# A change to a kernel

A Trainium2 kernel in raw Bass. Each change is traced through the code before it is run; then its result is given, and at the end why.

## The inputs

From the reference program:

~~~python
D_MODEL = 1024
BATCH = 1
SEQ = 512
DEPTH = 2
CTX_LEN = 256
GRID_W = 64
HEAD_DIM = 64
N_GROUPS = 4
GROUP_HEADS = D_MODEL // (N_GROUPS * HEAD_DIM)
GW = GROUP_HEADS * HEAD_DIM
D_MIX = N_GROUPS * GW
DIFF_HALF = HEAD_DIM // 2
Q_BLOCK = 128
ROPE_BASE = 10000.0
DECAY_LORA = 64
ICLR_LORA = 64
GATE_LORA = 128
RWKV_GN_EPS = 64e-5
RWKV_COLS = 3 * GW + 2 * DECAY_LORA + 2 * ICLR_LORA + GATE_LORA
GDN_CONV = 3
GDN_CHUNK = 64
GDN_COLS = 4 * GW + 4 * GROUP_HEADS
WIN_H = 8
WIN_W = 16
ATTN_COLS = 3 * GW
IN_COLS = ATTN_COLS + RWKV_COLS + GDN_COLS + ATTN_COLS
PEER_HEADS = 8
PEER_KEYS = 128
PEER_EXPERTS = PEER_KEYS * PEER_KEYS
PEER_QDIM = 256
PEER_HALF = PEER_QDIM // 2
PEER_TOPK = 16
PEER_BLOCK = 128
DN_ALPHA = (2 * DEPTH) ** 0.25
DN_BETA = (8 * DEPTH) ** -0.25
LN_EPS = 1e-5
kernel_name = 'hybrid_diffusion_parallel_groups_peer'
F32 = jnp.float32
~~~

The reference program's inputs, by name, type and shape:

~~~text
x: float32 [1, 512, 1024]
c: float32 [1, 1024]
ctx: float32 [1, 256, 1024]
c_ctx: float32 [1024]
w_ada: float32 [2, 1024, 6144]
b_ada: float32 [2, 6144]
w_in: float32 [2, 1024, 3728]
w_out: float32 [2, 1024, 1024]
ln_mix_g: float32 [2, 1024]
ln_mix_b: float32 [2, 1024]
ln_ffn_g: float32 [2, 1024]
ln_ffn_b: float32 [2, 1024]
diff_lam: float32 [2, 4, 32]
diff_norm_g: float32 [2, 64]
rwkv_mu: float32 [2, 2, 1152]
rwkv_w0: float32 [2, 2, 256]
rwkv_w2: float32 [2, 2, 64, 256]
rwkv_a0: float32 [2, 2, 256]
rwkv_a2: float32 [2, 2, 64, 256]
rwkv_g2: float32 [2, 128, 256]
rwkv_kk: float32 [2, 256]
rwkv_ka: float32 [2, 256]
rwkv_rk: float32 [2, 4, 64]
rwkv_ln_g: float32 [2, 256]
rwkv_ln_b: float32 [2, 256]
gdn_conv: float32 [2, 3, 768]
gdn_a_log: float32 [2, 2, 4]
gdn_dt_bias: float32 [2, 2, 4]
gdn_norm_g: float32 [2, 64]
nat_rpb: float32 [2, 4, 15, 31]
peer_wq: float32 [2, 1024, 2048]
peer_keys: float32 [2, 8, 2, 128, 128]
peer_u: float32 [2, 16384, 1024]
peer_v: float32 [2, 16384, 1024]
~~~

## The kernel

This version passes the check below. Parts that the changes do not touch are left out, as marked.

~~~python
from contextlib import ExitStack, contextmanager
import numpy as np
import concourse.bass as bass
import concourse.mybir as mybir
F32 = mybir.dt.float32
U32 = mybir.dt.uint32
ALU = mybir.AluOpType
ACT = mybir.ActivationFunctionType
X = mybir.AxisListType.X
P = 128
D = 1024
SEQ = 512
CTX = 256
TOK = CTX + SEQ
TILES = TOK // P
# ... lines 16 to 18 left out
HD = 64
HEADS = 4
GW = HEADS * HD
# ... lines 22 to 36 left out
C = 64
# ... lines 38 to 40 left out
PH, PK, TOPK = 8, 128, 16
EXPERTS = PK * PK
SLOTS = PH * TOPK
# ... lines 44 to 49 left out
def constants():
# ... lines 51 to 65 left out
    rope = np.zeros((2, TOK, HD), np.float32)
# ... lines 67 to 74 left out
    c["k_rope"] = np.ascontiguousarray(rope.reshape(2, TILES, P, HD).transpose(1, 2, 0, 3))
# ... lines 76 to 92 left out
def stage(nc, *names, pool_dmas=False):
    with ExitStack() as es:
        sems = [es.enter_context(nc.semaphore(n)) for n in names]
# ... lines 96 to 144 left out
def ada_stage(nc, t, s, consts):
    rounds = 2
    with ExitStack() as es:
# ... lines 148 to 152 left out
        ps = es.enter_context(psum(nc, 0, "ada_ps", [P, rounds, 512]))
        with stage(nc, "cond_in", "zeroed", "bias_in", "silu_done", "round_done", "row_done", "rows_out", "w0_in", "w1_in") as \
# ... lines 155 to 177 left out
            def _(act):
                act.wait_ge(zeroed, 1)
                act.wait_ge(cond_in, 16)
                act.activation(cond[:, :, 0:2], cc[:], ACT.Silu).then_inc(silu_done, 1)
# ... lines 182 to 197 left out
def attention_stages(nc, l, t, s, consts):
    with ExitStack() as es:
        sb = lambda n, sh: es.enter_context(sbuf(nc, l, n, sh))
        b = {"qA": sb("at_qA", [P, 2, TOK]), "kA": sb("at_kA", [P, 2, TOK]), "qD": sb("at_qD", [P, 2, TOK]),
             "kD": sb("at_kD", [P, 2, TOK]), "vA": sb("at_vA", [P, TILES, GW]), "vD": sb("at_vD", [P, TILES, GW]),
             "lam": sb("at_lam", [P, 8]), "g": sb("at_g", [P, HD])}
        qk_stage(nc, l, t, s, b, consts)
        attend_stage(nc, l, t, s, b, consts)
def qk_stage(nc, l, t, s, b, consts):
    with ExitStack() as es:
        sb = lambda n, sh: es.enter_context(sbuf(nc, l, "qk_" + n, sh))
        a, d, tab, rot, t2 = [[sb(f"{n}{u}", sh) for u in range(2)]
                              for n, sh in (("a", [P, 512]), ("d", [P, 512]), ("tab", [P, 2, HD]), ("rot", [P, 512]), ("t2", [P, 512]))]
        lv, pr, lam = sb("lv", [P, 4, 32]), sb("lv_prod", [P, 2, 32]), b["lam"]
        ps = es.enter_context(psum(nc, l, "qk_ps", [P, 2, 2, 4, P]))
# ... lines 213 to 215 left out
        with stage(nc, "in0", "in1", "v_in", "lv_in", "rot_ready", "tr_done", "copied", "dots_ready", "exps_ready", "dve_step") as \
# ... lines 217 to 219 left out
            def _(sp):
                for i in range(TILES):
# ... lines 222 to 230 left out
                for v, col in (("vA", COL_A), ("vD", COL_D)):
                    for first, last in ((0, CTX_TILES), (CTX_TILES, TILES)):
# ... lines 233 to 236 left out
            def _(v):
                link = chained(v, dve_step)
                for i in range(TILES):
# ... lines 240 to 257 left out
            def _(pe):
                for i in range(TILES):
# ... lines 260 to 271 left out
            def _(act):
                for i in range(TILES):
                    cols = slice(i * P, (i + 1) * P)
                    for n, (bank, q, k) in enumerate(((1, "qD", "kD"), (0, "qA", "kA"))):
                        act.wait_ge(tr_done, 2 * i + n + 1)
                        act.activation(b[q][:, :, cols], ps[:, i % 2, bank, 0:2], ACT.Copy, scale=HD ** -0.5 if q == "qD" else 1.0).then_inc(copied, 1)
                        act.activation(b[k][:, :, cols], ps[:, i % 2, bank, 2:4], ACT.Copy).then_inc(copied, 1)
                act.wait_ge(dots_ready, 1)
                act.activation(lam[:, 4:6], lam[:, 2:4], ACT.Exp).then_inc(exps_ready, 1)
def attend_stage(nc, l, t, s, b, consts):
    tiles = list(range(CTX_TILES, TILES)) + (list(range(CTX_TILES)) if l + 1 < DEPTH else [])
# ... lines 283 to 290 left out
    with ExitStack() as es:
        sb = lambda n, sh: es.enter_context(sbuf(nc, l, "at_" + n, sh))
        eA, eD = [[sb(f"{n}{u}", sh) for u in range(2)] for n, sh in (("eA", [P, 2, TOK]), ("eD", [P, TOK]))]
        pA, pD = [[sb(f"{n}{u}", [P, TOK]) for u in range(2)] for n in ("pA", "pD")]
        ptA, ptD = [[sb(f"{n}{u}", [P, TILES, P]) for u in range(2)] for n in ("ptA", "ptD")]
        sA, sD = [[sb(f"{n}{u}", [P, 4, 2]) for u in range(2)] for n in ("sA", "sD")]
        bias = [sb(f"bias{u}", [P, HEADS, SEQ]) for u in range(2)]
        o, sq, r = sb("o", [P, TILES, 2, GW]), sb("sq", [P, TILES, GW]), sb("r", [P, 3, TILES * HEADS])
# ... lines 299 to 301 left out
        ps = es.enter_context(psum(nc, l, "at_ps", [P, 8, 512]))
# ... lines 303 to 305 left out
        TURN, OUT = 6, 7
        with stage(nc, "scoreA_done", "scoreD_done", "expA_done", "expD_done", "maxA_ready", "maxD_ready", "probsA_ready", "probsD_ready", "bias0_in", "bias1_in",
# ... lines 308 to 369 left out
            def _(pe):
                def score_A(x):
# ... lines 372 to 374 left out
                    for c0 in range(0, keys_of(x), 512):
                        c1 = min(keys_of(x), c0 + 512)
                        for u in range(2):
                            at = 64 * (h % 2) + 32 * u
                            mm = pe.matmul(slotsA[:, u, c0:c1], b["qA"][at:at + 32, h // 2, i * P:(i + 1) * P], b["kA"][at:at + 32, h // 2, c0:c1], start=True, stop=True)
                            if c1 == keys_of(x):
                                mm.then_inc(scoreA_done, 1)
                def score_D(x):
                    i, h = pairs[x]
                    at = 64 * (h % 2)
                    if x:
                        pe.wait_ge(expD_done, x)
                    for c0 in range(0, keys_of(x), 512):
                        c1 = min(keys_of(x), c0 + 512)
                        mm = pe.matmul(slotD[:, c0:c1], b["qD"][at:at + 64, h // 2, i * P:(i + 1) * P], b["kD"][at:at + 64, h // 2, c0:c1], start=True, stop=True)
                    mm.then_inc(scoreD_done, 1)
                def turn(x, g, k):
# ... lines 392 to 396 left out
                    for kt in range(first, end):
                        tr = pe.transpose(ps[:, TURN, (kt - first) * P:(kt - first + 1) * P], (pA, pD)[g][x % 2][:, kt * P:(kt + 1) * P], consts["ident"][:])
                    tr.then_inc(turned, 1)
                def weigh(x, g):
# ... lines 401 to 406 left out
                    for kt in range(nk):
                        mm = pe.matmul(ps[:, OUT, g * GW + h * HD:g * GW + (h + 1) * HD], pt[:, kt, :], v[:, kt, h * HD:(h + 1) * HD], start=(kt == 0), stop=(kt == nk - 1))
# ... lines 409 to 445 left out
            def _(act):
# ... lines 447 to 459 left out
                def keep_turned(x, g):
                    if x >= 2:
                        act.wait_ge(av_done, 2 * (x - 2) + g + 1)
                    for k, (first, end) in enumerate(groups_of(x)):
                        act.wait_ge(turned, turn_at[(x, g, k)] + 1)
                        act.activation((ptA, ptD)[g][x % 2][:, first:end].rearrange("p k n -> p (k n)"), ps[:, TURN, 0:(end - first) * P], ACT.Copy).then_inc(pt_ready, 1)
# ... lines 466 to 481 left out
            def _(v):
# ... lines 483 to 524 left out
                def squares(m):
# ... lines 526 to 529 left out
                    link(v.tensor_reduce(r[:, 2, cols], sq[:, first:end].rearrange("p n (h e) -> p (n h) e", e=HD), X, ALU.add))
                    v.tensor_scalar(r[:, 0, cols], r[:, 2, cols], 1.0 / HD, NORM_EPS, ALU.mult, ALU.add).then_inc(sq_ready, 1)
                def normed(m):
                    first, end = BATCHES[m]
                    cols = slice(first * HEADS, end * HEADS)
                    heads = lambda x: x.rearrange("p n (h e) -> p n h e", e=HD)
                    v.wait_ge(root_done, m + 1)
                    link(v.reciprocal(r[:, 2, cols], r[:, 1, cols]))
                    link(v.tensor_tensor(heads(sq[:, first:end]), heads(o[:, first:end, 0]),
                                         r[:, 2, cols].rearrange("p (n h) -> p n h", h=HEADS).unsqueeze(3).to_broadcast([P, end - first, HEADS, HD]), ALU.mult))
                    v.tensor_tensor(o[:, first:end, 0].rearrange("p n (h e) -> p n h e", e=HD), heads(sq[:, first:end]),
                                    b["g"][:].unsqueeze(1).unsqueeze(1).to_broadcast([P, end - first, HEADS, HD]), ALU.mult).then_inc(o_ready, 1)
                for x in range(NX + 2):
                    if x >= 2 and x % HEADS == 1:
                        keep_out((x - 2) // HEADS)
                        if x == HEADS * BATCHES[0][1] + 1:
                            squares(0)
                    if x < NX:
                        max_A(x)
                    if 1 <= x <= NX:
                        probs_D(x - 1)
                    if x < NX:
                        max_D(x)
                        probs_A(x)
                    if x == 0 and later:
                        v.wait_ge(ab_in, 16 * (1 + 4 * DEPTH))
                        for m, (ll, a) in enumerate(later):
                            if a in (1, 4):
                                link(v.tensor_scalar(arow[:, m], arow[:, m], 1.0, None, ALU.add))
                    if x == HEADS * BATCHES[0][1] + 2:
                        normed(0)
                squares(1)
                normed(1)
def head_bc(x):
    return x.unsqueeze(2).to_broadcast(list(x.shape) + [HD])
def by_head(x):
    return x.rearrange("p (h e) -> p h e", e=HD)
def heads_of(x):
# ... lines 568 to 574 stand in the diff
    if l + 1 == DEPTH and i < CTX_TILES:
        for a, b in UNREAD:
            if a <= first < b:
                first = min(b, end)
            if a < end <= b:
                end = max(a, first)
    return first - col, end - col
def projection_order():
    jobs = [("norm", i, h) for i in range(2) for h in range(2)]
    load = 0
    for tiles in ((0, 1), (2, 3), (4, 5)):
        for n in range(len(SCAN_CHUNKS)):
            jobs += [("scan", i, n, load) for i in tiles]
            if tiles == (0, 1) and n < 4:
                jobs += [("norm", 2 + n, h) for h in range(2)]
            load += 1
    for n in range(len(ATTN_CHUNKS)):
        jobs += [("attn", i, n, load) for i in range(TILES)]
        load += 1
    return jobs, load
def inflow_stage(nc, l, t, s, consts):
    W, V = RWKV_COLS, GDN_QKV
    ND = 2 * HEADS
    NO = 3
    jobs, n_loads = projection_order()
    chunk_of = lambda job: (SCAN_CHUNKS if job[0] == "scan" else ATTN_CHUNKS)[job[2]]
    products = [r for r, job in enumerate(jobs) if job[0] != "norm"]
    order_of = {r: n for n, r in enumerate(products)}
    last_of = {jobs[r][3]: r for r in products}
    load_chunk = {jobs[r][3]: chunk_of(jobs[r]) for r in products}
    norm_job = {job[1:]: r for r, job in enumerate(jobs) if job[0] == "norm"}
    def needed(i):
        last = 1 if i < CTX_TILES else min(i + 1, TILES - 1)
        return max(order_of[r] for r in products if jobs[r][0] == "scan" and jobs[r][1] <= last)
    with ExitStack() as es:
        sb = lambda n, sh: es.enter_context(sbuf(nc, l, "pp_" + n, sh))
        uT, w = sb("uT", [P, KT, TOK]), [sb(f"win{u}", [P, KT, WCHUNK]) for u in range(2)]
        o = [sb(f"pout{u}", [P, WCHUNK]) for u in range(NO)]
        h, mod = [sb(f"h{u}", [P, D]) for u in range(2)], sb("mod", [P, 2, D])
        stats, mv = [sb(f"stats{u}", [P, 2, 6]) for u in range(2)], [sb(f"mv{u}", [P, 8]) for u in range(2)]
        mu, w2, a2, g2 = sb("mu", [P, 3, W]), sb("w2", [P, 2, GW]), sb("a2", [P, 2, GW]), sb("g2", [P, GW])
        w0, a0, kk_g, ka_g, rk_g = sb("w0", [P, 2 * GW]), sb("a0", [P, 2 * GW]), sb("kkg", [P, GW]), sb("kag", [P, GW]), sb("rkg", [P, GW])
        raw, f, fp, fn = sb("raw", [P, W]), sb("f", [P, W]), sb("fp", [P, W]), sb("fn", [P, W])
        low, lowT = sb("low", [P, 2, P]), sb("lowT", [P, 3, P])
        wr, ar, sg, ex, av = [sb(n, [P, 2, GW]) for n in ("wr", "ar", "sg", "ex", "av")]
# ... lines 620 to 631 stand in the diff
        over_dir = lambda x: x.unsqueeze(1).to_broadcast([P, 2, GW])
        quantity = lambda o, d, n: o[:, d, :, n].rearrange("p b a e -> p a b e")
        x, neg, ax, u8, den, z, z2, acc, top, g, gap, beta, egc, egap, bg = [x8[:, k, :] for k in range(15)]
        names = ["h0_in", "h1_in", "mod_in", "mod_free", "var_ready", "std_ready", "u_ready", "ring_done", "ring_kept", "w0_in", "w1_in", "gone0", "gone1", "gone2",
                 "zeroed", "params_in", "mid", "alog_ready", "tile_in", "tile_gone",
                 "f_ready", "low_ready", "low_done", "lowT_ready", "raw_done", "raw_ready", "gates_ready", "g_copied", "sums_done", "ex_ready", "exps_ready",
                 "sq_ready", "root_ready", "dve_step", "out_ready", "stored", "abs_ready", "exp_ready", "g_ready", "gsums_done", "conv_ready", "qkv_ready",
                 "gate_ready", "beta_ready", "gsq_ready", "groot_ready", "dec_ready", "gexps_ready", "gout_ready"]
        with stage(nc, *names, pool_dmas=True) as (block, *sems):
            (h0_in, h1_in, mod_in, mod_free, var_ready, std_ready, u_ready, ring_done, ring_kept, w0_in, w1_in, gone0, gone1, gone2,
             zeroed, params_in, mid, alog_ready, tile_in, tile_gone,
             f_ready, low_ready, low_done, lowT_ready, raw_done, raw_ready, gates_ready, g_copied, sums_done, ex_ready, exps_ready,
             sq_ready, root_ready, dve_step, out_ready, stored, abs_ready, exp_ready, g_ready, gsums_done, conv_ready, qkv_ready,
             gate_ready, beta_ready, gsq_ready, groot_ready, dec_ready, gexps_ready, gout_ready) = sems
            h_in, w_in, gone = (h0_in, h1_in), (w0_in, w1_in), (gone0, gone1, gone2)
            @block.sync
            def _(sp):
                wv = t["w_in"][l].rearrange("(k p) n -> p k n", p=P)
                def load_h(i):
                    if i >= 2:
                        sp.wait_ge(ring_done, norm_job[(i - 2, 1)] + 1)
                    sp.dma_start(h[i % 2][:], s["h"][i]).then_inc(h_in[i % 2], 16)
                def load_mod(i):
                    if i:
                        sp.wait_ge(mod_free, i)
# ... lines 657 to 675 left out
                sp.wait_ge(zeroed, 2)
                for d in range(2):
                    for dst, src in ((w2, "rwkv_w2"), (a2, "rwkv_a2")):
                        loads.append((dst[d * LORA:(d + 1) * LORA, d, :], t[src][l, d]))
                for dst, src in loads:
                    sp.dma_start(dst, src).then_inc(params_in, 16)
                for n in range(2, n_loads):
                    load_weights(n)
                    if n in (2, 3):
                        load_h(n + 2)
                for i in range(TILES):
                    sp.wait_ge(tile_gone, i + 1)
            @block.gpsimd
            def _(pool):
                pool.memset(w2[:], 0.0).then_inc(zeroed, 1)
                pool.memset(a2[:], 0.0).then_inc(zeroed, 1)
                def store_chunks(dst, src, i, back):
                    for d, tile in ((0, i), (1, back)):
                        for half in range(2):
                            pool.dma_start(dst[tile, half, d].rearrange("b t q a e -> t b (q a e)"),
                                           src[half * C:(half + 1) * C, d].rearrange("t b q a e -> t b (q a e)")).then_inc(stored, 16)
                for i in range(TILES):
                    back = (i + 4) % TILES + CTX_TILES
                    pool.wait_ge(dec_ready, i + 1)
                    for d, tile in ((0, i), (1, back)):
                        for half in range(2):
# ... lines 702 to 714 stand in the diff
                    pool.sem_inc(tile_gone, 1)
            @block.tensor
            def _(pe):
                def turn(r):
                    i, half = jobs[r][1:]
                    pe.wait_ge(u_ready, i + 1)
                    for k in range(4):
                        kk_ = 4 * half + k
                        tr = pe.transpose(ps[:, RING_AT + r % 4, k * P:(k + 1) * P], h[i % 2][:, kk_ * P:(kk_ + 1) * P], consts["ident"][:])
                    tr.then_inc(ring_done, 1)
                def product(r):
                    i, n, load = jobs[r][1:]
                    lo, hi = read_columns(l, i, *chunk_of(jobs[r]))
                    pe.wait_ge(w_in[load % 2], 16 * (load // 2 + 1))
                    pe.wait_ge(ring_kept, norm_job[(i, 1)] + 1)
                    for k in range(KT):
                        mm = pe.matmul(ps[:, RING_AT + r % 4, lo:hi], uT[:, k, i * P:(i + 1) * P], w[load % 2][:, k, lo:hi], start=(k == 0), stop=(k == KT - 1))
                    mm.then_inc(ring_done, 1)
                def turn_low(i):
                    pe.wait_ge(low_ready, 2 * i + 2)
                    if i:
                        pe.wait_ge(g_copied, i)
                    for n, src in enumerate((low[:, 0], f[:, 3 * GW + P:3 * GW + 2 * P], low[:, 1])):
                        tr = pe.transpose(ps[:, TURN, n * P:(n + 1) * P], src, consts["ident"][:])
                    tr.then_inc(low_done, 1)
                def widen(i):
# ... lines 741 to 748 left out
                    pe.matmul(ps[:, TURN, 0:GW], lowT[:, 2], g2[:], start=True, stop=True).then_inc(raw_done, 1)
# ... lines 750 to 763 left out
                for r in range(len(jobs) + 8):
# ... lines 765 to 768 left out
                    for i, at in enumerate(PREP_AT):
                        if r == at + 2:
                            turn_low(i)
                        if r == at + 3:
                            widen(i)
                        if r == at + 4:
# ... lines 775 to 777 left out
            def _(act):
# ... lines 779 to 781 left out
                def keep(r):
                    act.wait_ge(ring_done, r + 1)
                    if jobs[r][0] == "norm":
                        i, half = jobs[r][1:]
                        act.activation(uT[:, 4 * half:4 * half + 4, i * P:(i + 1) * P], ps[:, RING_AT + r % 4].rearrange("p (k n) -> p k n", k=4), ACT.Copy).then_inc(ring_kept, 1)
# ... lines 787 to 791 left out
                        act.wait_ge(gone[m % NO], 16 * (m // NO))
                    act.activation(o[m % NO][:, lo:hi], ps[:, RING_AT + r % 4, lo:hi], ACT.Copy).then_inc(ring_kept, 1)
                    act.wait_ge(ring_kept, r + 1)
                    act.dma_start(s["p"][p_row(i):p_row(i) + P, col + lo:col + hi], o[m % NO][:, lo:hi]).then_inc(gone[m % NO], 16)
                def load_tile(i):
                    last = needed(i)
                    for k in range(NO):
                        act.wait_ge(gone[k], 16 * len([m for m in range(last + 1) if m % NO == k]))
                    if i:
                        act.wait_ge(beta_ready, i)
                        act.wait_ge(gate_ready, i)
                        act.wait_ge(conv_ready, i)
                    rows = lambda shift: slice(p_row(i) + shift, p_row(i) + shift + P)
                    for dst, src in ((raw, s["p"][rows(0), COL_B:COL_B + W]), (gf, s["p"][rows(0), COL_C:COL_C + GDN_COLS]),
                                     (fp, s["p"][rows(-1), COL_B:COL_B + W]), (fn, s["p"][rows(1), COL_B:COL_B + W]),
                                     (gfp, s["p"][rows(-1), COL_C:COL_C + V]), (gfn, s["p"][rows(1), COL_C:COL_C + V])):
                        act.dma_start(dst[:], src).then_inc(tile_in, 16)
                def squash(i):
                    act.wait_ge(tile_in, 96 * (i + 1))
                    act.wait_ge(abs_ready, i + 1)
                    act.activation(u8, ax, ACT.Exp, scale=-1.0).then_inc(exp_ready, 1)
                def lows(i):
                    act.wait_ge(f_ready, i + 1)
                    act.activation(low[:, 0], f[:, 3 * GW:3 * GW + P], ACT.Tanh).then_inc(low_ready, 1)
                    act.activation(low[:, 1], f[:, 3 * GW + 2 * P:3 * GW + 3 * P], ACT.Sigmoid).then_inc(low_ready, 1)
                    act.activation(beta, gf[:, 4 * GW + ND:4 * GW + 2 * ND], ACT.Sigmoid).then_inc(beta_ready, 1)
# ... lines 818 to 826 stand in the diff
                    act.wait_ge(raw_ready, 2 * i + 1)
                    act.activation(flat(sg), flat(wr), ACT.Sigmoid).then_inc(gates_ready, 1)
# ... lines 829 to 835 stand in the diff
                    act.activation(n8[:, 2, :], n8[:, 1, :], ACT.Sqrt).then_inc(groot_ready, 1)
                def decays(i):
                    act.wait_ge(dec_ready, i + 1)
                    act.activation(egc, cols[:, 0], ACT.Exp).then_inc(gexps_ready, 1)
                    act.activation(egap, gap, ACT.Exp).then_inc(gexps_ready, 1)
                    act.wait_ge(ex_ready, i + 1)
                    act.activation(flat(e_in), ps[:, RAW_W, :], ACT.Exp, scale=DECAY).then_inc(exps_ready, 1)
                    act.activation(flat(e_neg), ps[:, RAW_W, :], ACT.Exp, scale=-DECAY).then_inc(exps_ready, 1)
                    act.activation(flat(e_ex), flat(ex), ACT.Exp, scale=DECAY).then_inc(exps_ready, 1)
                    act.wait_ge(sums_done, 2 * i + 2)
                    act.activation(flat(dec), ps[:, RAW_A, :], ACT.Exp, scale=DECAY).then_inc(exps_ready, 1)
                root(0)
                root(1)
                for r in range(len(jobs) + 8):
                    for i in range(2, TILES):
                        if r == max(4, norm_job[(i - 2, 1)] + 2):
                            root(i)
                    for i, at in enumerate(PREP_AT):
                        if r == at + 2:
                            lows(i)
                        if r == at + 4:
                            sigmoids(i)
                        if r == at + 5:
                            decays(i)
# ... lines 860 to 866 stand in the diff
                        if r == at + 1:
# ... lines 868 to 874 stand in the diff
            @block.vector
            def _(v):
                link = chained(v, dve_step)
                def norm(i):
                    hh, m = h[i % 2], mv[i % 2]
                    v.wait_ge(h_in[i % 2], 16 * (i // 2 + 1))
                    ln_first(v, link, hh, stats[i % 2], m, var_ready)
                    v.wait_ge(mod_in, 16 * (1 + (i >= CTX_TILES)))
                    ln_last(v, link, hh[:], hh[:], m, std_ready, i + 1)
                    link(v.tensor_tensor(hh[:], hh[:], mod[:, 1, :], ALU.mult))
                    link(v.tensor_tensor(hh[:], hh[:], mod[:, 0, :], ALU.add))
                    v.sem_inc(u_ready, 1)
                    v.sem_inc(mod_free, 1)
                def prepare(i):
                    r, k, val = f[:, 0:GW], f[:, GW:2 * GW], f[:, 2 * GW:3 * GW]
                    v.wait_ge(tile_in, 96 * (i + 1))
                    link(v.tensor_tensor(x, gf[:, 4 * GW:4 * GW + ND], dtb[:], ALU.add))
                    link(v.tensor_scalar(neg, x, -1.0, None, ALU.mult))
                    v.tensor_tensor(ax, x, neg, ALU.max).then_inc(abs_ready, 1)
                    v.tensor_scalar(top, x, 0.0, None, ALU.max)
                    if i:
                        v.wait_ge(low_done, i)
                    v.tensor_tensor(f[:], raw[:], mu[:, 1], ALU.mult)
                    v.tensor_tensor(fp[:], fp[:], mu[:, 0], ALU.mult)
                    link(v.tensor_tensor(fn[:], fn[:], mu[:, 2], ALU.mult))
                    link(v.tensor_tensor(f[:], f[:], fp[:], ALU.add))
                    link(v.tensor_tensor(f[:], f[:], fn[:], ALU.add))
                    v.sem_inc(f_ready, 1)
                    v.tensor_tensor(qkv[:], gf[:, 0:V], cw[:, 1], ALU.mult)
# ... lines 904 to 909 left out
                    link(v.tensor_reduce(n4[:, 0, :], by_head(sq[:]), X, ALU.add))
                    v.tensor_scalar(n4[:, 1, :], n4[:, 0, :], NORM_EPS, None, ALU.add).then_inc(sq_ready, 1)
# ... lines 912 to 926 left out
                    v.wait_ge(raw_done, 3 * i + 2)
                    v.tensor_tensor(flat(ar), ps[:, RAW_A, :], a0[:], ALU.add).then_inc(raw_ready, 1)
                    v.wait_ge(qkv_ready, i + 1)
                    link(v.tensor_tensor(gsq[:], qkv[:, 0:2 * GW], qkv[:, 0:2 * GW], ALU.mult))
                    link(v.tensor_reduce(n8[:, 0, :], by_head(gsq[:]), X, ALU.add))
                    v.tensor_scalar(n8[:, 1, :], n8[:, 0, :], NORM_EPS, None, ALU.add).then_inc(gsq_ready, 1)
                    v.wait_ge(gsums_done, i + 1)
                    if i:
                        v.wait_ge(tile_gone, i)
                    link(v.tensor_copy(cols[:], ps[:, GSUMS, 0:2 * ND].rearrange("p (a n) -> p a n", a=2)))
                    for ww in range(2):
                        for b in range(2):
                            v.tensor_copy(cols_b[:, b].rearrange("p (d w a) -> p d w a", d=2, w=2)[:, :, ww, :],
                                          cols[:, ww].rearrange("p (d a b) -> p d a b", d=2, a=2)[:, :, :, b])
                    v.tensor_tensor(gap, cols[:, 1], cols[:, 0], ALU.subtract).then_inc(dec_ready, 1)
                    v.wait_ge(root_ready, i + 1)
                    link(v.reciprocal(n4[:, 3, :], n4[:, 2, :]))
                    link(v.tensor_tensor(by_head(kk[:]), by_head(kk[:]), head_bc(n4[:, 3, :]), ALU.mult))
                    v.wait_ge(sums_done, 2 * i + 1)
                    v.wait_ge(gates_ready, 2 * i + 2)
                    v.tensor_tensor(flat(ex), ps[:, RAW_W, :], flat(sg), ALU.subtract).then_inc(ex_ready, 1)
                    v.tensor_tensor(kka[:], av[:], over_dir(kk[:]), ALU.mult)
                    link(v.scalar_tensor_tensor(kd[:], av[:], -1.0, over_dir(ka_g[:]), ALU.add, ALU.mult))
                    link(v.scalar_tensor_tensor(kd[:], kd[:], 1.0, over_dir(k), ALU.add, ALU.mult))
                    v.tensor_tensor(rks[:, 0], r, rk_g[:], ALU.mult)
# ... lines 952 to 958 stand in the diff
                    for d in range(2):
                        v.tensor_tensor(quantity(out, d, 0), heads_of(e_ex[:, d]), heads_of(kk[:]), ALU.mult)
                        v.tensor_tensor(quantity(out, d, 1), heads_of(e_neg[:, d]), heads_of(kka[:, d]), ALU.mult)
                        v.tensor_tensor(quantity(out, d, 2), heads_of(e_neg[:, d]), heads_of(kd[:, d]), ALU.mult)
                        last = v.tensor_tensor(quantity(out, d, 3), heads_of(e_in[:, d]), heads_of(r), ALU.mult)
                    v.wait_ge(g_copied, i + 1)
                    link(last)
                    v.sem_inc(out_ready, 1)
                    v.wait_ge(groot_ready, i + 1)
                    link(v.reciprocal(n8[:, 3, :], n8[:, 2, :]))
                    link(v.tensor_scalar(n8[:, 3, 0:HEADS], n8[:, 3, 0:HEADS], HD ** -0.5, None, ALU.mult))
                    link(v.tensor_tensor(by_head(qkv[:, 0:2 * GW]), by_head(qkv[:, 0:2 * GW]), head_bc(n8[:, 3, :]), ALU.mult))
                    v.wait_ge(gexps_ready, 2 * i + 2)
                    v.wait_ge(beta_ready, i + 1)
                    link(v.tensor_tensor(bg, beta, egc, ALU.mult))
                    gq, gk, gval = [qkv[:, m * GW:(m + 1) * GW] for m in range(3)]
                    for d in range(2):
                        hs = slice(d * HEADS, (d + 1) * HEADS)
                        for n, (src, by) in enumerate(((gk, bg), (gk, beta), (gk, None), (gq, None), (gq, egc), (gk, egap), (gval, beta))):
                            if by is None:
                                last = v.tensor_copy(quantity(gout, d, n), heads_of(src))
                            else:
                                last = v.tensor_tensor(quantity(gout, d, n), heads_of(src), heads_bc(by[:, hs]), ALU.mult)
                    link(last)
                    v.wait_ge(gate_ready, i + 1)
                    v.sem_inc(gout_ready, 1)
                for i in range(TILES):
# ... lines 986 to 990 left out
                for i in range(TILES):
# ... lines 992 to 995 left out
def chunk_stage(nc, l, t, s, consts):
# ... lines 997 to 999 left out
    with ExitStack() as es:
        sb = lambda n, sh: es.enter_context(sbuf(nc, l, "ch_" + n, sh))
        near, joins, eye = sb("near", [P, 2, 2, C]), sb("joins", [P, 6, 2, C]), sb("eye", [P, C])
        nat = [[sb(f"nat{k}_{u}", [P, 2, NQ[k] + 1, 2, HD]) for u in range(SLOTS_IN)] for k in range(2)]
# ... lines 1004 to 1006 left out
        at = [sb(f"at{k}", [P, N4, C]) for k in range(2)]
# ... lines 1008 to 1015 left out
        st, rhs, nn = [[sb(f"{n}{k}", [P, N4, HD]) for k in range(2)] for n in ("st", "rhs", "nn")]
        oo = [sb(f"oo{u}", [P, 2, N4, HD]) for u in range(2)]
        ps = es.enter_context(psum(nc, l, "ch_ps", [P, 8, 2, N4, C]))
# ... lines 1019 to 1034 left out
        with stage(nc, *names, *[f"nat_in{u}" for u in range(SLOTS_IN)]) as (block, *sems):
# ... lines 1036 to 1040 left out
            rhs_ready, nn_ready, st_ready, stored = (rhs0_ready, rhs1_ready), (nn0_ready, nn1_ready), (st0_ready, st1_ready), (stored0, stored1)
# ... lines 1042 to 1048 left out
            def _(sp):
# ... lines 1050 to 1062 left out
                def store(c):
# ... lines 1064 to 1068 left out
                    for k in range(2):
                        for b in range(2):
                            for d, place in ((0, c), (1, back)):
                                sp.dma_start(s["scan"][k, d, place].rearrange("t (a b e) -> b t a e", a=2, b=2)[b],
                                             half(oo[n % 2], b)[:, k, 2 * d:2 * d + 2]).then_inc(stored[n % 2], 16)
# ... lines 1074 to 1084 left out
                for u in range(2):
                    sp.wait_ge(stored[u], 16 * 8 * (len(kept) // 2))
            @block.gpsimd
            def _(pool):
# ... lines 1089 to 1091 left out
                for c in range(CHUNKS):
                    for lev in range(6):
                        for k in range(2):
# ... lines 1095 to 1098 left out
                            pool.tensor_tensor(by_pair(m[k][c % 2][:, lev]), by_pair(at[k][:]), over_pairs(joins[:, lev]), ALU.mult).then_inc(m_ready, 1)
# ... lines 1100 to 1252 left out
            def _(act):
                def keep_turned(c, g):
# ... lines 1255 to 1257 left out
                    act.activation(tp[g][c % 3][:], ps[:, A_BANKS[(0, 2, 0, 2, 1)[g]], 0:len(PAIRS[g])], ACT.Copy).then_inc(t_copied, 1)
                def keep_xy(c, lev):
                    for k in range(2):
                        act.wait_ge(xy_done[k], STEPS * c + lev)
                        act.activation(xy[k][:], ps[:, B_BANK[k]], ACT.Copy).then_inc(xy_ready[k], 1)
# ... lines 1263 to 1274 left out
                def keep_right(c):
                    act.wait_ge(rhs_done, 2 * c + 1)
                    act.activation(rhs[0][:], ps[:, S_BANK[0], 0], ACT.Copy).then_inc(rhs_ready[0], 1)
                def keep_solution(c):
                    act.wait_ge(n_done, 2 * c + 1)
                    act.activation(nn[0][:], ps[:, S_BANK[0], 0], ACT.Copy, scale=-1.0).then_inc(nn_ready[0], 1)
                def keep_outputs(c):
                    if c in kept:
                        n = kept.index(c)
                        if n >= 2:
                            act.wait_ge(stored[n % 2], 16 * 8 * (n // 2))
                        act.wait_ge(o_done, n + 1)
                        act.activation(oo[n % 2][:], ps[:, O_BANK], ACT.Copy).then_inc(o_ready, 1)
# ... lines 1288 to 1316 left out
            def _(v):
# ... lines 1318 to 1333 left out
                def near_decayed(c):
# ... lines 1335 to 1337 left out
                    v.tensor_copy(at[0][:], ps[:, A_BANKS[1], 0]).then_inc(at0_ready, 1)
                    v.wait_ge(dd_ready, 2 * c + 1)
                    v.tensor_tensor(at[1][:], ps[:, A_BANKS[1], 1], dd_a[:], ALU.mult).then_inc(at1_ready, 1)
# ... lines 1341 to 1381 left out
                def state(c):
                    v.wait_ge(ds_done, 2 * c + 1)
                    link(v.tensor_tensor(st[0][:], st[0][:], ps[:, S_BANK[0], 0], ALU.add))
                    v.tensor_tensor(st[0][:], st[0][:], head_bc(dec_in[c % SLOTS_IN][:]), ALU.mult).then_inc(st_ready[0], 1)
                    v.wait_ge(dec_ready, c + 1)
                    v.wait_ge(ds_done, 2 * c + 2)
                    link(v.tensor_tensor(st[1][:], st[1][:], head_bc(dec1[c % 3][:]), ALU.mult))
# ... lines 1389 to 1428 left out
def outflow_stage(nc, l, t, s, b, w, w_in, wq, consts):
    tiles = list(range(l * CTX_TILES, TILES))
# ... lines 1431 to 1433 left out
    with ExitStack() as es:
        sb = lambda n, sh: es.enter_context(sbuf(nc, l, "mx_" + n, sh))
        lg, lb, gg, g, bb, gate = sb("lg", [P, GW]), sb("lb", [P, GW]), sb("gg", [P, HD]), sb("g", [P, D]), sb("b", [P, D]), sb("gate", [P, D])
# ... lines 1437 to 1440 left out
        ps = es.enter_context(psum(nc, l, "mx_ps", [P, 8, 512]))
        mix_bank = lambda j: (6, 0)[j % 2]
        mixed = lambda j: ps[:, mix_bank(j):mix_bank(j) + 2].rearrange("p a b -> p (a b)")
        names = ["wq_in", "once_in", "keys_in", "y0_in", "y1_in", "h0_in", "h1_in", "gate_in", "po_var", "po_root", "y_ready", "turn_done", "yT_ready", "mix_done", "mix_free", "z_var", "z_std",
                 "z_ready", "stored"]
        with stage(nc, *names, *ROUTE_SEMS) as (block, *sems):
            (wq_in, once_in, keys_in, y0_in, y1_in, h0_in, h1_in, gate_in, po_var, po_root, y_ready, turn_done, yT_ready, mix_done, mix_free, z_var, z_std,
             z_ready, stored, *rs) = sems
# ... lines 1449 to 1452 left out
            def _(sp):
                def load_y(j):
# ... lines 1455 to 1462 left out
                    sp.dma_start(rp[u][:], s["rwpost"][i]).then_inc(y_in[u], 16)
                    sp.dma_start(gp[u][:], s["gdpost"][i]).then_inc(y_in[u], 16)
                    for col in (0, 3 * GW):
                        sp.dma_start(y[u][:, col:col + GW], s["y"][i * P:(i + 1) * P, col:col + GW]).then_inc(y_in[u], 16)
                def load_h(j):
                    if j >= 2:
                        sp.wait_ge(stored, 16 * (j - 1))
# ... lines 1470 to 1476 left out
                def store(j):
                    sp.wait_ge(z_ready, j + 1)
                    sp.dma_start(s["h"][tiles[j]], z[j % 2][:]).then_inc(stored, 16)
# ... lines 1480 to 1499 left out
                sp.wait_ge(stored, 16 * NT)
# ... lines 1501 to 1538 left out
            def _(act):
# ... lines 1540 to 1545 left out
                def turned_y(j):
                    if j >= 2:
                        act.wait_ge(mix_done, j - 1)
                    for h in range(2):
                        act.wait_ge(turn_done, 2 * j + h + 1)
                        act.activation(yT[j % 2][:, 4 * h:4 * h + 4, :].rearrange("p k n -> p (k n)"), ps[:, 4 + h], ACT.Copy).then_inc(yT_ready, 1)
# ... lines 1552 to 1575 left out
            def _(v):
                link = chained(v, r["q"]["dve_step"])
                def po_first(j):
# ... lines 1579 to 1583 left out
                    link(v.tensor_reduce(q[:, 0, 0:HEADS], by_head(yb), X, ALU.add))
                    link(v.tensor_scalar(q[:, 0, 0:HEADS], q[:, 0, 0:HEADS], 1.0 / HD, None, ALU.mult))
                    link(v.tensor_tensor(by_head(yb), by_head(yb), head_bc(q[:, 0, 0:HEADS]), ALU.subtract))
                    link(v.tensor_tensor(sq[:], x[:, :, 0], x[:, :, 0], ALU.mult))
                    link(v.tensor_reduce(q[:, 1, :], sq[:].rearrange("p k (h e) -> p (k h) e", e=HD), X, ALU.add))
                    link(v.tensor_scalar(q[:, 2, 0:HEADS], q[:, 1, 0:HEADS], 1.0 / HD, GN_EPS, ALU.mult, ALU.add))
                    v.tensor_scalar(q[:, 2, HEADS:], q[:, 1, HEADS:], 1.0 / HD, NORM_EPS, ALU.mult, ALU.add).then_inc(po_var, 1)
                def po_last(j):
# ... lines 1592 to 1598 left out
                    link(v.tensor_tensor(x[:, :, 0].rearrange("p k (h e) -> p k h e", e=HD), x[:, :, 0].rearrange("p k (h e) -> p k h e", e=HD),
                                         q[:, 4, :].rearrange("p (k h) -> p k h", k=2).unsqueeze(3).to_broadcast([P, 2, HEADS, HD]), ALU.mult))
# ... lines 1601 to 1603 left out
                    link(v.tensor_tensor(by_head(yc), by_head(yc), gg[:].unsqueeze(1).to_broadcast([P, HEADS, HD]), ALU.mult))
# ... lines 1605 to 1669 left out
    sb = lambda n, sh, dt=F32: es.enter_context(sbuf(nc, l, "ro_" + n, sh, dt))
# ... lines 1671 to 1681 left out
    b, q, ps, n = r["b"], r["q"], r["ps"], p - r["first"]
# ... lines 1683 to 1691 left out
    b, q, ps, n, banks = r["b"], r["q"], r["ps"], p - r["first"], r["q_banks"]
# ... lines 1693 to 1707 left out
    b, q, ps, n, banks = r["b"], r["q"], r["ps"], p - r["first"], r["s_banks"]
# ... lines 1709 to 1719 left out
def route_turned(act, r, p, h):
    b, q, n = r["b"], r["q"], p - r["first"]
    act.wait_ge(q["tr_done"], 2 * n + h + 1)
    act.activation(b["tbT"][:, 4 * h:4 * h + 4, :].rearrange("p k n -> p (k n)"), r["ps"][:, r["tr_banks"][h]], ACT.Copy).then_inc(q["tbT_ready"], 1)
def route_keep_queries(act, r, p, g):
# ... lines 1725 to 1728 left out
    act.activation(b["qT"][:, g % 2].rearrange("p k n -> p (k n)"), r["ps"][:, banks[g % len(banks)]], ACT.Copy).then_inc(q["q_ready"], 1)
def route_keep_scores(act, r, p, g):
# ... lines 1731 to 1734 left out
    act.activation(b["sc"][:, 4 * g:4 * g + 4, :].rearrange("p k n -> p (k n)"), r["ps"][:, banks[g % len(banks)]], ACT.Copy).then_inc(q["s_ready"], 1)
# ... lines 1736 to 1754 left out
def route_step(v, link, r, p, n):
# ... lines 1756 to 1774 left out
    elif n < 32:
        x, step = (n - 26) // 3, (n - 26) % 3
        eq = cand[:].rearrange("p h k n -> p (h k) n")
        if step == 0:
            at = posf[:, x].rearrange("p h k -> p (h k)").unsqueeze(2).to_broadcast([P, SLOTS, TOPK])
            link(v.tensor_tensor(eq, at, b["iota"][:].unsqueeze(1).to_broadcast([P, SLOTS, TOPK]), ALU.is_equal))
# ... lines 1781 to 1798 left out
def peer_stage(nc, l, t, s, b, wq, consts):
    tiles = list(range(l * CTX_TILES, TILES))
# ... lines 1801 to 1805 left out
    with ExitStack() as es:
        sb = lambda n, sh, dt=F32: es.enter_context(sbuf(nc, l, "pe_" + n, sh, dt))
# ... lines 1808 to 1813 left out
        ps = es.enter_context(psum(nc, l, "pe_ps", [P, 8, 512]))
        y_bank = lambda p: 4 + 2 * (p % 2)
        y_of = lambda p: ps[:, y_bank(p):y_bank(p) + 2].rearrange("p a b -> p (a b)")
        names = ["const_in", "dots_done", "pe_used", "gelu_done", "w_ready", "diag_ready", "res_in", "gate_in", "y_var", "y_std", "z_ready", "stored"]
        with stage(nc, *names, *[f"row_in{k}" for k in range(RING)], *ROUTE_SEMS, pool_dmas=True) as (block, *sems):
            const_in, dots_done, pe_used, gelu_done, w_ready, diag_ready, res_in, gate_in, y_var, y_std, z_ready, stored = sems[:12]
# ... lines 1820 to 1837 left out
            def _(sp):
# ... lines 1839 to 1847 left out
                def post_loads(p):
                    if p:
                        sp.wait_ge(stored, 16 * p)
# ... lines 1851 to 1853 left out
                def store(p):
                    sp.wait_ge(z_ready, p + 1)
                    sp.dma_start(s["h"][tiles[p]], z[:]).then_inc(stored, 16)
# ... lines 1857 to 1866 left out
                sp.wait_ge(stored, 16 * NT)
# ... lines 1868 to 1890 left out
            def _(act):
# ... lines 1892 to 1894 left out
                def weight(n):
# ... lines 1896 to 1900 left out
                    act.activation(wts[p % 2][:, col], wts[p % 2][:, col], ACT.Copy, scale=gates[p % 2][:, col]).then_inc(w_ready, 1)
# ... lines 1902 to 1904 left out
                    act.activation(diag[:, n % DIAGS, :], consts["ident"][:], ACT.Copy, scale=wts[p % 2][:, col]).then_inc(diag_ready, 1)
# ... lines 1906 to 1923 left out
            def _(v):
# ... lines 1925 to 1930 left out
                def post(p, part):
# ... lines 1932 to 1948 left out
                for step in range(N):
                    p, k = step // SLOTS, step % SLOTS
                    dot(step)
                    if p and 3 <= k < 6:
                        post(p - 1, k - 3)
                    if p and 7 <= k < 10:
                        post(p - 1, k - 4)
# ... lines 1956 to 1962 left out
                for part in range(6):
                    post(NT - 1, part)
# ... lines 1965 to 1988 left out
def build(nc, t, out):
    with ExitStack() as es:
        dram = lambda n, s: nc.dram_tensor(n, s, F32, kind="Internal").ap()
        s = {
            "cond": dram("cond_dram", (P, KT, 32)),
            "h": dram("h_dram", (TILES + 1, P, D)),
# ... lines 1995 to 1997 left out
            "rw": dram("rw_dram", (2 * TILES, 2, 2, 2, C, 5, 2, HD)),
            "rwdec": dram("rwdec_dram", (2 * TILES * 2, 2, GW)),
            "rwpost": dram("rwpost_dram", (TILES, P, 2, GW)),
            "gd": dram("gd_dram", (2 * TILES, 2, 2, 2, C, 7, 2, HD)),
            "gdcol": dram("gdcol_dram", (2 * TILES * 2, 2, 2, C, HEADS)),
            "gdpost": dram("gdpost_dram", (TILES, P, GW)),
# ... lines 2004 to 2011 left out
        load_once(nc, [(consts["ident"][:], t["k_ident"]), (consts["sums"][:], t["k_sums"]), (consts["rows"][:], t["k_rows"]),
                       (s["h"][0:CTX_TILES].rearrange("i p n -> (i p) n"), t["ctx"]),
                       (s["h"][CTX_TILES:TILES].rearrange("i p n -> (i p) n"), t["x"]),
                       (s["h"][TILES], t["x"][0:P]),
# ... lines 2016 to 2028 left out
        load_once(nc, [(out, s["h"][CTX_TILES:TILES].rearrange("i p n -> (i p) n"))])
# ... lines 2030 to 2062 left out
~~~

## The check

Each version is built for the chip and then run in the instruction-level simulator with its race detector on. The run must end, and the outputs must be finite and agree with the reference within bounds. A version can fail by a data race, a semaphore race, a deadlock, NaN or inf, wrong values, a read of memory that it has not written, or a refusal by the build. The simulator fills memory that was never written with NaN and refuses most reads of bytes that still belong to an earlier tile. The race detector takes semaphore waits and drains, with what follows from them, as order. Queue order serves between TensorE's matmuls and transposes, except in the row-tile case below; on another engine it does not order a compute instruction's write after an earlier compute instruction's read, whatever the distance. It also counts as data races, when nothing orders them, two engines on one PSUM bank and 32-partition quadrant, reads included; two matmuls from different row tiles of one tiling mode into one bank and quadrant; and two Pool instructions in which different Q7 cores both read or both write the same 16 partitions, the cores being counted from each operand's start partition. A wait on an engine's compute instruction covers its earlier compute instructions. Most reads of SBUF or PSUM bytes last written under another tensor's name are refused, padding included.

## Change 1, to the kernel above

~~~diff
--- before.py
+++ after.py
@@ -568,7 +568,8 @@
     return x.rearrange("p (a b e) -> p a b e", a=2, b=2)
 def heads_bc(x):
     return x.rearrange("p (a b) -> p a b", a=2).unsqueeze(3).to_broadcast([P, 2, 2, HD])
-PREP_AT = (23, 29, 35, 43, 49, 55)
+PREP_AT = (25, 30, 37, 44, 50, 56)
+TILE_AT = (22, 27, 32, 42, 46, 52)
 UNREAD = [(COL_A, COL_A + GW), (COL_B, COL_B + GW), (COL_B + 3 * GW + 4 * LORA, COL_C + GW), (COL_D, COL_D + GW)]
 def read_columns(l, i, col, wide):
     first, end = col, col + wide
@@ -620,12 +621,12 @@
         e_in, e_neg, e_ex, dec = [sb(n, [P, 2, GW]) for n in ("ein", "eneg", "eex", "dec")]
         kk, sq, kd, kka = sb("kk", [P, GW]), sb("sq", [P, GW]), sb("kd", [P, 2, GW]), sb("kka", [P, 2, GW])
         n4 = sb("n4", [P, 4, HEADS])
-        out, post, rks = sb("out", [P, 2, 2, 5, 2, HD]), sb("post", [P, 2, GW]), sb("rks", [P, 2, GW])
+        out, post, rks = sb("out", [P, 2, 2, 5, 2, HD]), sb("post", [P, 2, 2, GW]), sb("rks", [P, 2, GW])
         cw, alog, dtb = sb("cw", [P, 3, V]), sb("alog", [P, ND]), sb("dtb", [P, ND])
         gf, gfp, gfn = sb("gf", [P, GDN_COLS]), sb("gfp", [P, V]), sb("gfn", [P, V])
         qkv, gsq, n8 = sb("qkv", [P, V]), sb("gsq", [P, 2 * GW]), sb("n8", [P, 4, ND])
         x8, cols, cols_b = sb("x8", [P, 16, ND]), sb("cols", [P, 2, ND]), sb("cols_b", [P, 2, ND])
-        gout, gpost = sb("gout", [P, 2, 2, 7, 2, HD]), sb("gpost", [P, GW])
+        gout, gpost = sb("gout", [P, 2, 2, 7, 2, HD]), sb("gpost", [P, 2, GW])
         ps = es.enter_context(psum(nc, l, "pp_ps", [P, 8, 512]))
         RING_AT, TURN, RAW_W, RAW_A, GSUMS = 4, 0, 1, 2, 3
         flat = lambda x: x[:].rearrange("p a b -> p (a b)")
@@ -702,13 +703,13 @@
                             pool.dma_start(s["gdcol"][tile * 2 + half, d].rearrange("b t m -> t b m"),
                                            cols_b[half * C:(half + 1) * C, :, 4 * d:4 * d + 4]).then_inc(stored, 16)
                     pool.wait_ge(gate_ready, i + 1)
-                    pool.dma_start(s["gdpost"][i], gpost[:]).then_inc(stored, 16)
+                    pool.dma_start(s["gdpost"][i], gpost[:, i % 2]).then_inc(stored, 16)
                     pool.wait_ge(exps_ready, 4 * i + 4)
                     for d, tile in ((0, i), (1, back)):
                         pool.dma_start(s["rwdec"][tile * 2:tile * 2 + 2, d], dec[0:C + 1:C, d, :]).then_inc(stored, 16)
                     pool.wait_ge(out_ready, i + 1)
                     store_chunks(s["rw"], out, i, back)
-                    pool.dma_start(s["rwpost"][i], post[:]).then_inc(stored, 16)
+                    pool.dma_start(s["rwpost"][i], post[:, i % 2]).then_inc(stored, 16)
                     pool.wait_ge(gout_ready, i + 1)
                     store_chunks(s["gd"], gout, i, back)
                     pool.wait_ge(stored, 16 * 16 * (i + 1))
@@ -818,9 +819,9 @@
                 def gates(i):
                     act.wait_ge(low_done, i + 1)
                     act.activation(lowT[:], ps[:, TURN, 0:3 * P].rearrange("p (a b) -> p a b", a=3), ACT.Copy).then_inc(lowT_ready, 1)
-                    if i:
-                        act.wait_ge(tile_gone, i)
-                    act.activation(gpost[:], gf[:, 3 * GW:4 * GW], ACT.Silu).then_inc(gate_ready, 1)
+                    if i >= 2:
+                        act.wait_ge(tile_gone, i - 1)
+                    act.activation(gpost[:, i % 2], gf[:, 3 * GW:4 * GW], ACT.Silu).then_inc(gate_ready, 1)
                     act.wait_ge(conv_ready, i + 1)
                     act.activation(qkv[:], qkv[:], ACT.Silu).then_inc(qkv_ready, 1)
                 def sigmoids(i):
@@ -829,7 +830,9 @@
                     act.wait_ge(raw_ready, 2 * i + 2)
                     act.activation(flat(av), flat(ar), ACT.Sigmoid).then_inc(gates_ready, 1)
                     act.wait_ge(raw_done, 3 * i + 3)
-                    act.activation(post[:, 1], ps[:, TURN, 0:GW], ACT.Copy).then_inc(g_copied, 1)
+                    if i >= 2:
+                        act.wait_ge(tile_gone, i - 1)
+                    act.activation(post[:, i % 2, 1], ps[:, TURN, 0:GW], ACT.Copy).then_inc(g_copied, 1)
                     act.wait_ge(sq_ready, i + 1)
                     act.activation(n4[:, 2, :], n4[:, 1, :], ACT.Sqrt).then_inc(root_ready, 1)
                     act.wait_ge(gsq_ready, i + 1)
@@ -860,7 +863,7 @@
                     if r < len(jobs):
                         keep(r)
                     for i, at in enumerate(PREP_AT):
-                        if i == 0 and r == at - 1:
+                        if i == 0 and r == TILE_AT[0]:
                             act.wait_ge(params_in, 16 * 17)
                             act.activation(alog[:], alog[:], ACT.Exp).then_inc(alog_ready, 1)
                             load_tile(0)
@@ -868,7 +871,7 @@
                             squash(i)
                         if r == at + 2:
                             gates(i)
-                        if i + 1 < TILES and r == max(at + 3, PREP_AT[i + 1] - 2):
+                        if i + 1 < TILES and r == TILE_AT[i + 1]:
                             load_tile(i + 1)
                 for k in range(NO):
                     act.wait_ge(gone[k], 16 * len([m for m in range(len(products)) if m % NO == k]))
@@ -952,7 +955,7 @@
                     link(v.tensor_tensor(sq[:], kd[:, 0], kd[:, 1], ALU.add))
                     link(v.tensor_tensor(rks[:, 1], rks[:, 0], sq[:], ALU.mult))
                     link(v.tensor_reduce(n4[:, 0, :], by_head(rks[:, 1]), X, ALU.add))
-                    v.tensor_tensor(by_head(post[:, 0]), by_head(val), head_bc(n4[:, 0, :]), ALU.mult)
+                    v.tensor_tensor(by_head(post[:, i % 2, 0]), by_head(val), head_bc(n4[:, 0, :]), ALU.mult)
                     for d in range(2):
                         v.tensor_copy(quantity(out, d, 4), heads_of(val))
                     v.wait_ge(exps_ready, 4 * i + 4)
~~~

### Trace

1. The hunks in order.
- `PREP_AT` becomes (25, 30, 37, 44, 50, 56), and `TILE_AT` (22, 27, 32, 42, 46, 52) is new. Both are indices of the Activation loop, and `PREP_AT` is also used by the TensorE loop.
- `post` grows from [P,2,GW] to [P,2,2,GW].
- `gpost` grows from [P,GW] to [P,2,GW].
- The Pool DMAs read `gpost[:, i % 2]` and `post[:, i % 2]`.
- `gates(i)` replaces the wait `tile_gone >= i` by `tile_gone >= i-1` for i >= 2, and writes slot i%2.
- `sigmoids(i)` gains the same wait before its copy from the TURN bank into `post[:, i % 2, 1]`.
- `load_tile(0)` and its parameter wait run at `TILE_AT[0]`; `load_tile(i+1)` runs at `TILE_AT[i+1]`.
- VectorE writes `post[:, i % 2, 0]`.

2. Job numbers. The scan columns are 1152 + 1040 = 2192. A matmul output stays within 512 columns, so at least 5 chunks are needed. The old tile 0 load ran after keep(22), and the last scan job of tiles 0 and 1 is 11 + 2n for n chunks, so n <= 5. Hence n = 5. Norms of tiles 0 and 1 are r = 0..3; scans of (0,1) with the norms of 2..5 are 4..21; scans of (2,3) are 22..31; scans of (4,5) are 32..41. Attention begins at 42.

3. Does any `load_tile` wait for a store that its own queue issues later? `needed(0)` and `needed(1)` reach r=21, and the loads are at 22 and 27. `needed(2)` covers tiles up to 3, so r=31, load at 32. `needed(3)` covers tiles up to 4, so r=40, load at 42. `needed(4)` and `needed(5)` reach r=41, loads at 46 and 52. `keep(r)` precedes the load in one iteration, so every awaited `gone` DMA has been issued. Tile 2 moves from 33 to 32 and still has one job in hand.

4. Can the `gone` waits be met by mixed increments? `keep` runs `act.wait_ge(gone[m % NO], 16 * (m // NO))` before it reuses a slot, so one DMA at most is in flight per semaphore. A later DMA on that semaphore means that the awaited value was already complete. That wait closes it.

5. Load against the tile's consumers. `load_tile(i)` overwrites `raw`, `gf`, `fp`, `fn`, `gfp` and `gfn` after `beta_ready`, `gate_ready` and `conv_ready` reach i. The producers of the first two must come earlier on Activation. gates(0) is at r=27, with load_tile(1) at 27. The `r == at + 2` test stands before the load test within the same i, so gates(0) is first. gates(1) is at 32 with load 2 at 32; gates(2) at 39 with load 3 at 42; gates(3) at 46 with load 4 at 46; gates(4) at 52 with load 5 at 52. `gates` itself waits `conv_ready >= i+1`, so the load adds no circular wait.

6. Could `tile_in` count two tiles at once? Squashes are at r = 26, 31, 38, 45, 51, 57, and the following loads are at 27, 32, 42, 46, 52. Activation therefore waits 96*(i+1) before it issues the next six DMAs. VectorE waits the same value at the head of `prepare(i)`, and the next load waits for `conv_ready` from after that point. For tile 1: both waits for 192 precede the third tile's DMAs. No ambiguity.

7. The smallest `PREP_AT` gap is now 5 (25 to 30), where it was 6. Activation runs squash(0) at 26, lows and gates(0) at 27, sigmoids(0) at 29, decays(0) at 30, then squash(1) at 31. squash(1) waits `abs_ready >= 2`, which needs VectorE to finish prepare(0). The last Activation inputs of prepare(0), `exps_ready` 4 and `gexps_ready` 2, are issued at r=30. Nothing crosses. TensorE runs its three printed steps at 27, 28, 29 and then 32; `turn_low(1)` waits `g_copied >= 1`, from sigmoids(0) at 29. The other gaps are 6 or 7.

The last tile: 56 + 5 = 61. The loops cover `len(jobs) + 8`; 42 scan and norm jobs and at least 18 attention jobs (1536 columns in chunks of at most 512, over six tiles) give at least 68. All steps run. The roots, at r=13 at the latest, precede every load.

8. Who frees the `gpost` slot? gates(0) writes slot 0 and gates(1) slot 1, both without a wait and both new. gates(2) writes slot 0 after `tile_gone >= 1`. Pool raises that after `stored >= 16*16`. The per-tile count is gdcol 4, gdpost 1, rwdec 2, rw 4, rwpost 1, gd 4, which is 16, so every DMA read of tile 0 has landed. gates(5) waits for 4, covering tile 3 in slot 1.

9. And `post`? Activation writes half 1 of slot i%2 after `tile_gone >= i-1`, the same argument. VectorE writes half 0 after `v.wait_ge(tile_gone, i)`, which is stricter. Pool's read waits `out_ready`, raised after `v.wait_ge(g_copied, i + 1)` and `link(last)`, so both halves are present. Slot shapes [P,2,GW] and [P,GW] match `rwpost[i]` and `gdpost[i]`.

10. What else did the removed `tile_gone >= i` in gates(i) protect? Pool DMAs read `cols_b`, `dec`, `out`, `gout`, `post` and `gpost`. `cols_b`, `out` and `gout` are written by VectorE after its own `tile_gone` wait. `dec` is written by Activation in decays(i), which has no direct `tile_gone` wait; this is the suspicious one. decays(i) begins with `act.wait_ge(dec_ready, i + 1)`, and VectorE raises `dec_ready` after `v.wait_ge(tile_gone, i)`. At i=1 that proves that tile 0's rwdec DMAs finished. Closed.

11. Could TensorE have leaned on that removed wait? The `lowT` copy and `lowT_ready` stood before it in `gates`, so that signal never carried it. `sg` and `av` are not Pool sources, and gates_ready still follows decays(i-1) on Activation, which waited both `sums_done` values. The waits inside `widen` at 741 to 748 are left out. decays(i-1) still precedes gates(i) on Activation, at r = 30 against 32 at the tightest.

12. A circular wait with Pool? gates(2) waits tile_gone 1, which needs only tile 0: `dec_ready`, `gate_ready`, `exps_ready`, `out_ready`, `gout_ready` of tile 0, all issued by r=30. The new wait is weaker than the old, so no cycle appears.

13. Space. The growth is 2048 + 1024 = 3072 bytes per partition. With `WCHUNK` at 512 the inflow buffers before the change are:
- uT 24576, win 32768, pout 6144, h and mod 16384, stats and mv 160: 80032.
- mu 13824, w2/a2/g2 5120, w0/a0 4096, three gains 3072, raw to fn 18432: 124576.
- low/lowT 2560, five gates 10240, four exponentials 8192, kk to kka 6144, n4 64, out 10240, post/rks 4096: 166112.
- cw/alog/dtb 9280, gf/gfp/gfn 10304, qkv/gsq/n8 5248, x8/cols 640, gout 14336, gpost 1024: 206944.

After the change this is 210016, against about 212992 by the Trainium skill's SBUF size table (224 KiB less the 16 KiB scratch). That leaves about 2,800 bytes for `consts`, of which `ident` takes 512. The shapes of `sums` and `rows`, and `WCHUNK` itself, are left out, so the total cannot be completed. It stays a risk, not a finding.

14. Weighing. No printed line yields a race, a cycle or an unwritten read. The riskiest new access is Activation running ahead with `gpost`, `post` and then `dec`; the slot waits for tile i-2 and the `dec_ready` chain close it. The early load of tile 2 at r=32 needs r=31 and has it. The remaining doubt is SBUF room for the 3072 bytes. The forecast is a pass.

Verdict before the run: it passes the check (chance of passing: 84 in 100).

### Result

The version passed the check. It also gave the right result on a Trainium2 chip.

## Why change 1 passed

A near version failed with a data race:

~~~text
RaceCondition: Single-core race (core 0)
WRITE(pp_post0) without proper synchronization with prior op READ(pp_post0) that updates stored to 192, but this WRITE only waited on stored >= 0. The prior op is SDMA packets on SWDGE queue 0 (qPoolDynamic) engines 0,1,2,3,4,5,6,7,8,9,10,11,12,13,14,15 (#11 on engine 0).
Prior Instruction I-367 :  PL DMACopy out=[dt.float32@rwpost_dram_set:[[512, 128], [1, 512]]] in=[dt.float32@pp_post0_set:[[512, 128], [1, 512]]] queue=qPoolDynamic mode=Copy oob_is_err=True cce_op=AluOpType.bypass single_packet=False ant_dge_precooked=False  update:S[stored]+=16
[cut]
~~~

From that version to this one:

~~~diff
--- before.py
+++ after.py
@@ -622,5 +622,5 @@
         kk, sq, kd, kka = sb("kk", [P, GW]), sb("sq", [P, GW]), sb("kd", [P, 2, GW]), sb("kka", [P, 2, GW])
         n4 = sb("n4", [P, 4, HEADS])
-        out, post, rks = sb("out", [P, 2, 2, 5, 2, HD]), sb("post", [P, 2, GW]), sb("rks", [P, 2, GW])
+        out, post, rks = sb("out", [P, 2, 2, 5, 2, HD]), sb("post", [P, 2, 2, GW]), sb("rks", [P, 2, GW])
         cw, alog, dtb = sb("cw", [P, 3, V]), sb("alog", [P, ND]), sb("dtb", [P, ND])
         gf, gfp, gfn = sb("gf", [P, GDN_COLS]), sb("gfp", [P, V]), sb("gfn", [P, V])
@@ -710,5 +710,5 @@
                     pool.wait_ge(out_ready, i + 1)
                     store_chunks(s["rw"], out, i, back)
-                    pool.dma_start(s["rwpost"][i], post[:]).then_inc(stored, 16)
+                    pool.dma_start(s["rwpost"][i], post[:, i % 2]).then_inc(stored, 16)
                     pool.wait_ge(gout_ready, i + 1)
                     store_chunks(s["gd"], gout, i, back)
@@ -831,5 +831,7 @@
                     act.activation(flat(av), flat(ar), ACT.Sigmoid).then_inc(gates_ready, 1)
                     act.wait_ge(raw_done, 3 * i + 3)
-                    act.activation(post[:, 1], ps[:, TURN, 0:GW], ACT.Copy).then_inc(g_copied, 1)
+                    if i >= 2:
+                        act.wait_ge(tile_gone, i - 1)
+                    act.activation(post[:, i % 2, 1], ps[:, TURN, 0:GW], ACT.Copy).then_inc(g_copied, 1)
                     act.wait_ge(sq_ready, i + 1)
                     act.activation(n4[:, 2, :], n4[:, 1, :], ACT.Sqrt).then_inc(root_ready, 1)
@@ -954,5 +956,5 @@
                     link(v.tensor_tensor(rks[:, 1], rks[:, 0], sq[:], ALU.mult))
                     link(v.tensor_reduce(n4[:, 0, :], by_head(rks[:, 1]), X, ALU.add))
-                    v.tensor_tensor(by_head(post[:, 0]), by_head(val), head_bc(n4[:, 0, :]), ALU.mult)
+                    v.tensor_tensor(by_head(post[:, i % 2, 0]), by_head(val), head_bc(n4[:, 0, :]), ALU.mult)
                     for d in range(2):
                         v.tensor_copy(quantity(out, d, 4), heads_of(val))
~~~

The easiest place to break is Activation's copy of the TURN bank into `post`. Old `gates(i)` waited `tile_gone >= i`, and this also protected the later copy in `sigmoids(i)` on the same engine. The change weakens it to `i - 1`, with none for i = 1.

VectorE's `v.wait_ge(tile_gone, i)` does not help. It stands after the `raw_ready` increments that `sigmoids(i)` waits for, so the copy can run before it.

The near version kept a single `post`. Its message names the `rwpost` DMA as the reader, with `stored` at 192. The tile 0 DMAs up to it are 4 gdcol, 1 gdpost, 2 rwdec, 4 rw and 1 rwpost: 12 x 16 = 192. The write waited on `stored >= 0`, which fits tile 1. The message as printed does not name the writer; likely it is Activation's `post[:, 1]` copy.

Here `post[:, i % 2, 1]` puts tile 1 in the other slot. Tile 2 returns to slot 0 only after `tile_gone >= 1`, raised once `stored` reaches 256. The wait in `gates(2)` already gives that order; the added wait in `sigmoids` repeats it. The rule comes from the code and the message: a compute instruction on another engine may rewrite a buffer only after a wait covering the DMA that reads it.

The trace in hindsight. Steps 8 and 9 decided it: 16 DMAs per tile, two slots, reuse after `tile_gone >= i-1`. Step 10 closed `dec` through `dec_ready`. Recounted: the job numbers, the load and gate positions, and, for a `WCHUNK` of 512, the space total of 210016 bytes all hold.

Step 9 reached the right `post` argument but did not say that at i = 1 only the second slot protects Activation's copy.

Step 11 left `widen` partly unseen and step 13 rested on a `WCHUNK` of 512 and unprinted `consts` shapes; the pass settles that the build finds room and that the check sees no race there.

To carry over. When a wait before one buffer's write is weakened because that buffer was doubled, list every later write on the same engine that relied on the wait, and check the first trip that now has no wait.
